# A change to a kernel

A Trainium2 kernel in raw Bass. Each change is traced through the code before it is run; then its result is given, and at the end why.

## The inputs

From the reference program:

~~~python
D_MODEL = 2048
BATCH = 1
SEQ = 512
DEPTH = 1
NORM_EPS = 1e-6
SSD_D_INNER = D_MODEL
SSD_HEAD_DIM = 64
SSD_N_HEADS = SSD_D_INNER // SSD_HEAD_DIM
SSD_D_STATE = 128
SSD_N_GROUPS = 8
SSD_CONV_WIDTH = 4
SSD_CONV_DIM = SSD_D_INNER + 2 * SSD_N_GROUPS * SSD_D_STATE
SSD_CHUNK = 128
HG_D = D_MODEL
HG_N_HEADS = 16
HG_K_DIM = HG_D // HG_N_HEADS
HG_V_DIM = HG_D // HG_N_HEADS
HG_KEY_TOTAL = HG_N_HEADS * HG_K_DIM
HG_VAL_TOTAL = HG_N_HEADS * HG_V_DIM
HG_CHUNK = 64
PEER_HEADS = 8
PEER_N_KEYS = 128
PEER_N_EXPERTS = PEER_N_KEYS * PEER_N_KEYS
PEER_TOPK = 16
PEER_D_QUERY = 256
PEER_D_HALF = PEER_D_QUERY // 2
PEER_TOKEN_BLOCK = 128
IN_SIZES = (SSD_D_INNER, SSD_CONV_DIM, SSD_N_HEADS, HG_KEY_TOTAL, HG_KEY_TOTAL, HG_VAL_TOTAL, HG_D, D_MODEL, D_MODEL)
IN_DIM = SSD_D_INNER + SSD_CONV_DIM + SSD_N_HEADS + 2 * HG_KEY_TOTAL + HG_VAL_TOTAL + HG_D + 2 * D_MODEL
kernel_name = 'hybrid_ssd_hgrn2_peer_block'
_drawn_inputs = setup_inputs
def setup_inputs(seed: int = 0) -> dict:
    key = jax.random.key(seed)
    ks = jax.random.split(key, 24)
    f32 = jnp.float32
    nrm = lambda k, shp, sc: jax.random.normal(k, shp, f32) * sc
    dt0 = jnp.exp(jax.random.uniform(ks[5], (DEPTH, SSD_N_HEADS), f32, np.log(1e-3), np.log(1e-1)))
    return {
        'x': jax.random.normal(ks[0], (BATCH, SEQ, D_MODEL), f32),
        'norm_mix_w': 1.0 + nrm(ks[1], (DEPTH, D_MODEL), 0.02),
        'w_in': nrm(ks[2], (DEPTH, D_MODEL, IN_DIM), D_MODEL ** -0.5),
        'ssd_conv_w': nrm(ks[3], (DEPTH, SSD_CONV_WIDTH, SSD_CONV_DIM), SSD_CONV_WIDTH ** -0.5),
        'ssd_conv_b': nrm(ks[4], (DEPTH, SSD_CONV_DIM), 0.02),
        'ssd_dt_bias': dt0 + jnp.log(-jnp.expm1(-dt0)),
        'ssd_a_log': jnp.log(jax.random.uniform(ks[6], (DEPTH, SSD_N_HEADS), f32, 1.0, 16.0)),
        'ssd_d': 1.0 + nrm(ks[7], (DEPTH, SSD_N_HEADS), 0.1),
        'ssd_norm_w': 1.0 + nrm(ks[8], (DEPTH, SSD_D_INNER), 0.02),
        'hg_lb': nrm(ks[9], (DEPTH + 1, HG_KEY_TOTAL), 0.1),
        'hg_norm_w': 1.0 + nrm(ks[10], (DEPTH, HG_V_DIM), 0.02),
        'w_ssd_br': nrm(ks[11], (DEPTH, SSD_D_INNER, D_MODEL), SSD_D_INNER ** -0.5),
        'w_hg_br': nrm(ks[12], (DEPTH, HG_D, D_MODEL), HG_D ** -0.5),
        'w_out': nrm(ks[13], (DEPTH, D_MODEL, D_MODEL), D_MODEL ** -0.5),
        'norm_ffn_w': 1.0 + nrm(ks[14], (DEPTH, D_MODEL), 0.02),
        'peer_w_q': nrm(ks[15], (DEPTH, D_MODEL, PEER_HEADS * PEER_D_QUERY), D_MODEL ** -0.5),
        'peer_sub_keys': nrm(ks[16], (DEPTH, PEER_HEADS, 2, PEER_N_KEYS, PEER_D_HALF), PEER_D_HALF ** -0.5),
        'peer_u': nrm(ks[17], (DEPTH, PEER_N_EXPERTS, D_MODEL), D_MODEL ** -0.5),
        'peer_v': nrm(ks[18], (DEPTH, PEER_N_EXPERTS, D_MODEL), PEER_HEADS ** -0.5),
        'final_norm_w': 1.0 + nrm(ks[19], (D_MODEL,), 0.02),
    }
def setup_inputs(seed=0):
    import zlib
    import numpy as np
    out = dict(_drawn_inputs(seed))
    spreads = {}
    factors = {'ssd_norm_w': 31.002,
     'hg_lb': 5.271,
     'hg_norm_w': 44.831,
     'final_norm_w': 24.684,
     'norm_ffn_w': 16.513}
    for name, (base, spread) in spreads.items():
        noise = np.random.default_rng([zlib.crc32(name.encode()), seed]).standard_normal(out[name].shape)
        drawn = base * np.exp(spread * noise) if base else spread * noise
        out[name] = __import__('jax').numpy.asarray(drawn.astype(out[name].dtype))
    for name, factor in factors.items():
        out[name] = (out[name] * factor).astype(out[name].dtype)
    return out
~~~

## The kernel

This version passes the check below. Parts that the changes do not touch are left out, as marked.

~~~python
from contextlib import ExitStack, contextmanager
import numpy as np
import concourse.bass as bass
from concourse import mybir
F32 = mybir.dt.float32
F32R = mybir.dt.float32r
U32 = mybir.dt.uint32
ALU = mybir.AluOpType
ACT = mybir.ActivationFunctionType
AX_X = mybir.AxisListType.X
EXP_LN_SET = "natural_log_exp_and_others"
EXP_TANH_SET = "exp_and_others"
P = 128
T = 512
D = 2048
KT = D // P
CH = 128
NC = T // CH
# ... lines 19 to 26 left out
HG_TILES = 4
LEVELS = 7
HALVES = [CH >> (l + 1) for l in range(LEVELS)]
PEER_HEADS = 8
KEYS = 128
TOPK = 16
GT = 32
HK = PEER_HEADS * TOPK
# ... lines 35 to 40 stand in the diff
LATE = KT - EARLY
LAG = 2
DT_FROM = 4
ts = bass.ts
ds = bass.ds
def one(ap):
    return ap.rearrange("a p n -> (a p) n")
def one_of(ap, k):
    return ap[:, ds(k, 1)].rearrange("p a n -> p (a n)")
class Chain:
    def __init__(self, engine, done):
        self.engine, self.done = engine, done
        self.start, self.at, self.per, self.turn = 0, 0, 0, 0
    def after(self, ins):
        self.at += 1
        ins.then_inc(self.done, 1)
        self.engine.wait_ge(self.done, self.turn * self.per + (self.start + self.at))
# ... lines 58 to 66 left out
        def sem(name):
            made.append(ctx.enter_context(nc.semaphore(f"{stage}_{name}")))
            return made[-1]
# ... lines 70 to 75 left out
class Weights:
    def __init__(self, nc, ctx):
        with nc.sbuf_tensor("gate_table", [P, 2 * KEYS * GT], F32, side="right") as table:
# ... lines 79 to 95 stand in the diff
        sem = lambda n: ctx.enter_context(nc.semaphore(f"ring_{n}"))
        self.raw, self.high, self.low = sb("raw", F32), sb("high", F32R), sb("low", F32R)
        self.landed = [sem("landed0"), sem("landed1")]
        self.high_ready, self.low_ready, self.used = sem("high_ready"), sem("low_ready"), sem("used")
        self.base = 0
def load_tile(sp, ring, slot, tile, n):
# ... lines 102 to 105 left out
    sp.dma_start(into, tile).then_inc(ring.landed[slot], 16)
def half_pair(tiles, first, half):
    return tiles[first, :, half * (D // 2):(half + 1) * (D // 2)].rearrange("a p d -> p a d")
def load_ahead(sp, ring, tiles, following):
    if following is not None:
        for s in range(2):
            load_tile(sp, ring, s, following[s], tiles + s)
def split_high(nc, act, ring, slot, n, pair):
    act.wait_ge(ring.landed[slot], 16 * pair + (8 * ring.base + 16))
# ... lines 115 to 143 left out
def start_stage(nc, dram, ring, x, shared, eps, rstd):
    with ExitStack() as ctx:
        sem = ctx.enter_context(semaphores(nc, "start"))
        squares = ctx.enter_context(nc.sbuf_tensor("start_squares", [P, KT, T], F32))
        mean = ctx.enter_context(nc.psum_tensor("start_mean", [P, T], F32))
        landed = [sem(f"landed{q}") for q in range(4)]
# ... lines 150 to 154 left out
        def _(sp):
            for q in range(4):
                sl = slice(q * QUARTER, (q + 1) * QUARTER)
                sp.dma_start(x[:, sl], dram["x_t"][:, sl]).then_inc(landed[q], 16)
                if q == 0:
                    sp.dma_start(shared["ones"][:], dram["ones"]).then_inc(ones_landed, 16)
            for s in range(2):
                sp.dma_start(ring.raw[:, s], dram["w_ssd"][s]).then_inc(ring.landed[s], 16)
# ... lines 163 to 167 left out
        def _(act):
            nc.scalar.preload_act_table_set(EXP_LN_SET)
            for q in range(4):
                act.wait_ge(landed[q], 16)
# ... lines 172 to 175 left out
            nc.scalar.activation(rstd, mean[:], ACT.Ln, bias=eps[:], scale=1.0 / D).then_inc(logged, 1)
# ... lines 177 to 189 left out
        def _(dve):
            nc.vector.memset(eps[:], EPS).then_inc(eps_ready, 1)
            for q in range(4):
# ... lines 193 to 195 left out
                nc.vector.tensor_tensor(squares[:, first], squares[:, first], squares[:, second],
                                        ALU.add).then_inc(paired, 1)
            dve.wait_ge(ring.landed[0], 16)
# ... lines 199 to 202 left out
def ssd_stage(nc, dram, ring, h, const, streams, norm_mix_w, in_rstd, y_out, gates_out, following):
    G = SSD_GROUPS
    with ExitStack() as ctx:
        sb = lambda n, s, dt=F32: ctx.enter_context(nc.sbuf_tensor(f"sb_ssd_{n}", s, dt))
        ps = lambda n, s: ctx.enter_context(nc.psum_tensor(f"ssd_{n}", s, F32))
        sem = ctx.enter_context(semaphores(nc, "ssd"))
# ... lines 209 to 282 left out
        def _(sp):
# ... lines 284 to 288 left out
            def store(f):
                sp.wait_ge(y_ready, f + 1)
                for t in range(2):
                    sp.dma_start(one(y_out[ds(2 * f + t, 1)]), y_norm[:, t]).then_inc(y_stored, 16)
# ... lines 293 to 302 left out
                load_tile(sp, ring, i % 2, dram["w_mix_s"][2 * (LATE + i)], G * SSD_TILES + i)
# ... lines 304 to 396 left out
        def _(pe):
# ... lines 398 to 423 left out
            def turn(dst, src, done):
# ... lines 425 to 427 left out
                last.then_inc(done, 1)
# ... lines 429 to 516 left out
        def _(dve):
# ... lines 518 to 534 left out
            def time_steps():
# ... lines 536 to 542 left out
                v.tensor_scalar(dtw[:], dte[:], 1.0, None, ALU.add).then_inc(dt_ln, 1)
# ... lines 544 to 568 left out
            def sigmoid(u, s):
                dve.wait_ge(tanh_done, SSD_TILES * u + s + 1)
                v.tensor_scalar(sig[:, s], half_tanh[:, s % 2], 1.0, 0.5, ALU.add, ALU.mult).then_inc(sig_done, 1)
# ... lines 572 to 586 left out
            def next_state(p, c):
# ... lines 588 to 591 left out
                else:
                    chain.after(v.tensor_tensor(state[:], state[:],
                                                chunk_dec[:].unsqueeze(2).to_broadcast([P, HPG, HD]), ALU.mult))
                    v.tensor_tensor(state[:], state[:], new, ALU.add).then_inc(state_ready, 1)
# ... lines 596 to 675 left out
                body(u, True, True, True)
            chain.leave(G - 2)
# ... lines 678 to 684 stand in the diff
        sb = lambda n, s, dt=F32: ctx.enter_context(nc.sbuf_tensor(f"sb_hg_{n}", s, dt))
        ps = lambda n, s: ctx.enter_context(nc.psum_tensor(f"hg_{n}", s, F32))
        sem = ctx.enter_context(semaphores(nc, "hg"))
        mask = sb("mask", [P, LEVELS + 1, CH])
# ... lines 689 to 705 left out
        masked = sb("masked", [P, LEVELS + 1, CH])
        probs = sb("probs", [P, 2, CH])
# ... lines 708 to 712 left out
        ps_lev = ps("ps_lev", [P, LEVELS + 1, CH])
        ps_o = ps("ps_o", [P, T])
# ... lines 715 to 720 stand in the diff
        f_exp, q_tanh, g_tanh, f_ready, f_log, b_ready = (
            sem(n) for n in ("f_exp", "q_tanh", "g_tanh", "f_ready", "f_log", "b_ready"))
# ... lines 723 to 741 left out
        def _(sp):
            sp.dma_start(mask[:], dram["level_mask"]).then_inc(consts, 16)
            sp.dma_start(lb_in[:], dram["hg_lb"]).then_inc(consts, 16)
# ... lines 745 to 765 stand in the diff
            nc.scalar.preload_act_table_set(EXP_LN_SET)
            act.wait_ge(lb_step, 1)
            nc.scalar.activation(lb_in[:], lb_in[:], ACT.Exp).then_inc(lb_step, 1)
            def body(u, proj, comp, fin):
                p, e = u - 1, u - 2
                def next_high(s):
                    n = HG_TILES * u + s
# ... lines 773 to 780 left out
                if proj:
                    act.wait_ge(ring.used, ring.base + HG_TILES * u + 3)
# ... lines 783 to 788 left out
                    act.wait_ge(ring.used, ring.base + HG_TILES * u + 4)
# ... lines 790 to 803 left out
                if proj:
                    next_high(3)
                    act.wait_ge(ring.used, ring.base + HG_TILES * u + 6)
                    act.wait_ge(acc_read, HG_TILES * u + 4)
# ... lines 808 to 817 left out
        def _(pe):
# ... lines 819 to 843 left out
            def body(u, proj, comp, fin):
# ... lines 845 to 857 left out
                if fin:
                    pe.wait_ge(squared, e + 1)
                    nc.tensor.matmul(ps_k[:], const["ones"], o_sq[:], start=True, stop=True).then_inc(summed, 1)
                if comp:
                    pe.wait_ge(lev_ready, p + 2)
                    pe.wait_ge(acc_read, HG_TILES * p + 5)
# ... lines 864 to 888 left out
            with pe.Fori(2, H) as u:
                body(u, True, True, True)
            body(H, False, True, True)
            body(H + 1, False, False, True)
        @block.vector
        def _(dve):
# ... lines 895 to 897 left out
            vec.nop().then_inc(a_read, 1)
            vec.nop().then_inc(o_weighed, 1)
# ... lines 900 to 905 stand in the diff
            chain.after(vec.tensor_tensor(lb_max[:], lb_in[:, 0], lb_in[:, 1], ALU.max))
            vec.tensor_tensor(lb_in[:], lb_in[:], lb_max[:].unsqueeze(1).to_broadcast([P, 2, KT]),
                              ALU.subtract).then_inc(lb_step, 1)
            dve.wait_ge(lb_step, 2)
            chain.after(vec.tensor_tensor(lb_max[:], lb_in[:, 0], lb_in[:, 1], ALU.add))
            chain.after(vec.reciprocal(lb_max[:], lb_max[:]))
            chain.after(vec.tensor_tensor(lb[:, 0], lb_in[:, 0], lb_max[:], ALU.mult))
            chain.after(vec.tensor_scalar(lb[:, 1], lb[:, 0], -1.0, 1.0, ALU.mult, ALU.add))
            def low(u, s):
                slot, n = s % 2, HG_TILES * u + s
# ... lines 916 to 918 left out
            def take_f(u):
                dve.wait_ge(f_exp, u + 1)
                vec.tensor_scalar(sg[:], f[:], 1.0, None, ALU.add).then_inc(acc_read, 1)
                dve.wait_ge(acc_read, HG_TILES * u + 3)
                chain.after(vec.reciprocal(sg[:], sg[:]))
                vec.tensor_scalar(f[:], sg[:], lb[:, 1, ds(u, 1)], lb[:, 0, ds(u, 1)],
                                  ALU.mult, ALU.add).then_inc(f_ready, 1)
# ... lines 926 to 934 left out
            def twice_swish(dst, src, tanh_done, value, taken):
                dve.wait_ge(tanh_done, value)
                vec.scalar_tensor_tensor(dst[:], sg[:], 1.0, src[:], ALU.add, ALU.mult).then_inc(acc_read, 1)
                dve.wait_ge(acc_read, taken)
            def take_probs(p, c):
# ... lines 940 to 944 left out
                vec.tensor_reduce(probs[:, c % 2], masked[:].rearrange("p l t -> p t l"), AX_X,
                                  ALU.add).then_inc(probs_ready, 1)
            def next_state(p, c):
# ... lines 948 to 950 left out
                else:
                    vec.scalar_tensor_tensor(state[:], state[:], k_end[:, c:c + 1], ps_state[:],
                                             ALU.mult, ALU.add).then_inc(state_ready, 1)
# ... lines 954 to 1045 left out
def mix_stage(nc, name, w, ring, h, y_src, prior, dst, following, gates=None, split=None):
    with ExitStack() as ctx:
        sb = lambda n, s, dt=F32: ctx.enter_context(nc.sbuf_tensor(f"sb_{name}_{n}", s, dt))
        ps = lambda n, s: ctx.enter_context(nc.psum_tensor(f"{name}_{n}", s, F32))
        sem = ctx.enter_context(semaphores(nc, name))
# ... lines 1051 to 1056 left out
        gate = sb("gate", [P, T])
        mixed = sb("mixed", [P, T])
        before = sb("before", [P, T])
# ... lines 1060 to 1071 left out
        def _(sp):
# ... lines 1073 to 1077 left out
            def load_prior(n):
                if prior is not None:
                    sp.dma_start(before[:], one(prior[ds(n, 1)])).then_inc(before_landed, 16)
            def store(n):
                sp.wait_ge(mixed_ready, n + 1)
                sp.dma_start(one(dst[ds(n, 1)]), mixed[:]).then_inc(stored, 16)
            def load_late(sp):
                for n in range(late, KT):
                    load_tile(sp, ring, n % 2, w[2 * n + 1], n + late)
                    sp.wait_ge(gate_ready, n + 1)
                    sp.dma_start(before[:], gates[n - late]).then_inc(before_landed, 16)
# ... lines 1089 to 1120 left out
        def _(act):
# ... lines 1122 to 1130 left out
            def mixed_high(i):
                count = min(2, KT - 1 - 2 * i)
# ... lines 1133 to 1177 left out
        def _(dve):
# ... lines 1179 to 1185 left out
            def mixed_low(i):
                count = min(2, KT - 1 - 2 * i)
# ... lines 1188 to 1191 left out
            def late_body(n):
                dve.wait_ge(before_landed, 16 * (n - late) + 16)
                dve.wait_ge(mixed_ready, n)
                nc.vector.tensor_scalar(gate[:], before[:], 1.0, 0.5, ALU.add, ALU.mult).then_inc(gate_ready, 1)
# ... lines 1196 to 1198 left out
                nc.vector.tensor_tensor(mixed[:], acc[n % 2][:], gate[:], ALU.mult).then_inc(mixed_ready, 1)
            def body(n, first, last=False):
# ... lines 1201 to 1203 left out
                nc.vector.tensor_scalar(gate[:], half_tanh[:], 1.0, 0.5, ALU.add, ALU.mult).then_inc(gate_ready, 1)
# ... lines 1205 to 1214 left out
                else:
                    chain.after(product_done)
                    dve.wait_ge(before_landed, 16 * n + 16)
                    nc.vector.tensor_tensor(mixed[:], mixed[:], before[:], ALU.add).then_inc(mixed_ready, 1)
# ... lines 1219 to 1232 left out
def out_stage(nc, dram, ring, m, x_mid, x_tok, rstd, const, following):
    with ExitStack() as ctx:
        sb = lambda n, s, dt=F32: ctx.enter_context(nc.sbuf_tensor(f"sb_out_{n}", s, dt))
        sem = ctx.enter_context(semaphores(nc, "out"))
        m_high, m_low = m
        acc = [ctx.enter_context(nc.psum_tensor(f"out_acc{i}", [P, T], F32)) for i in range(2)]
        x_landed, added = sem("x_landed"), sem("added")
# ... lines 1240 to 1249 left out
        def _(sp):
            sp.dma_start(x_mid[:], dram["x_t"]).then_inc(x_landed, 16)
            def store(n, slot):
                sp.wait_ge(turn_read, n + 3)
                sp.dma_start(x_tok[:, :, ds(P * n, P)], tok[:, slot]).then_inc(tok_stored[slot], 16)
# ... lines 1255 to 1269 left out
        def _(act):
# ... lines 1271 to 1273 left out
            def square_of(n, slot):
                act.wait_ge(added, n + 3)
# ... lines 1276 to 1298 left out
            nc.scalar.activation(rstd, mean[:], ACT.Ln, bias=const["eps"], scale=1.0 / D).then_inc(logged, 1)
# ... lines 1300 to 1303 left out
        def _(pe):
            nc.tensor.nop().then_inc(summed, 2)
            def turn(n, slot):
                pe.wait_ge(added, n + 3)
# ... lines 1308 to 1311 left out
            def project(n, slot):
                pe.wait_ge(ring.low_ready, ring.base + n + 1)
                pe.wait_ge(added, n + 1)
# ... lines 1315 to 1331 left out
        def _(dve):
            nc.vector.nop().then_inc(added, 2)
            dve.wait_ge(x_landed, 16)
            with dve.Fori(0, KT // 2) as i:
                for s in range(2):
                    dve.wait_ge(ring.used, ring.base + 2 * i + (s + 3))
                    x = x_mid[:, ds(2 * i + s, 1)].rearrange("p a t -> p (a t)")
                    nc.vector.tensor_tensor(x, x, acc[s][:], ALU.add).then_inc(added, 1)
    ring.base += KT
def gather(pool, rows, table, row_of, k, slot):
    return pool.indirect_dma_start(rows[0:OWN, slot], None, table,
                                   bass.IndirectOffsetOnAxis(ap=row_of[0:OWN, k:k + 1], axis=0))
def route_stage(nc, dram, ring, h, x, norm_w, rstd, const, scratch, row_of, weight, weights, following):
    with ExitStack() as ctx:
        sb = lambda n, s, dt=F32: ctx.enter_context(nc.sbuf_tensor(f"sb_rt_{n}", s, dt))
        ps = lambda n, s: ctx.enter_context(nc.psum_tensor(f"rt_{n}", s, F32))
        sem = ctx.enter_context(semaphores(nc, "rt"))
        HEADS = PEER_HEADS
        FIRST = 4 * HEADS
        BEFORE = 2 * HEADS
        PAIRS = (KEYS - BEFORE) // 2
# ... lines 1353 to 1360 stand in the diff
        table = weights.table[:].rearrange("p (b j t) -> p b j t", b=2, j=KEYS)
# ... lines 1362 to 1370 stand in the diff
        rows = x.rearrange("p (s a) t -> p s (a t)", s=SLOTS)
        dot = sb("dot", [P, SLOTS])
        dots = sb("dots", [P, HK])
        spare = weights.table[:]
        at = [0]
        def carve(*shape):
            n = int(np.prod(shape))
            at[0] += n
            assert at[0] <= 2 * KEYS * GT
            names = "abcde"[:len(shape)]
            return spare[:, at[0] - n:at[0]].rearrange(
                f"p ({' '.join(names)}) -> p {' '.join(names)}", **dict(zip(names, shape)))
        keys = carve(KT, KEYS)
        query = carve(2, T)
        score = carve(2, NC, KEYS)
        top = carve(2, NC, TOPK)
        top_at = carve(2, NC, TOPK).bitcast(U32)
        top_key = carve(2, NC, TOPK)
        pair = carve(NC, TOPK, TOPK)
        best_at = carve(NC, TOPK).bitcast(U32)
        half_at = carve(NC, TOPK).bitcast(U32)
        half_pos = carve(NC, TOPK)
        hit = pair
# ... lines 1394 to 1399 stand in the diff
        acc_read = sem("acc_read")
        score_done = sem("score_done")
# ... lines 1402 to 1407 left out
        placed = sem("placed")
        made = sem("made")
        taken = sem("taken")
# ... lines 1411 to 1416 stand in the diff
        dot_kept = sem("dot_kept")
        own_gelu = sem("own_gelu")
        v_landed, v_weighted, v_split = sem("v_landed"), sem("v_weighted"), sem("v_split")
        block = ctx.enter_context(nc.Block())
        @block.sync
        def _(sp):
            for half in range(2):
# ... lines 1424 to 1429 stand in the diff
                load_tile(sp, ring, slot, one(dram["u_tiles"][ds(key, 1)]), n)
            def store(n, key, s):
                sp.wait_ge(acc_read, n + 3)
                sp.dma_start(one(scratch["gelu"][ds(key, 1)]), gelu[:, s]).then_inc(gelu_stored[s], 16)
# ... lines 1434 to 1460 left out
            def gate_block(blk, buf):
                with sp.Fori(0, BLOCK_TURNS) as j:
                    turn(blk * BLOCK_TURNS + j + FREE_PAIRS)
                sp.wait_ge(taken, blk * (GT // GROUP) + (GT // GROUP + BANKS))
                sp.dma_start(scratch["gates"][ds(blk, 1)].rearrange("b i j t -> (b i) j t"),
                             table[:, buf]).then_inc(table_stored, 16)
            with sp.Fori(0, BLOCKS // 2) as b2:
                for buf in range(2):
                    gate_block(2 * b2 + buf, buf)
# ... lines 1470 to 1475 stand in the diff
            turn(PAIRS - 2, 1)
            load_ahead(sp, ring, FIRST + 2 * PAIRS, following)
            turn(PAIRS - 1, 0)
            for s in range(2):
                sp.wait_ge(gelu_stored[s], 16 * (KEYS // 2 + 1))
        @block.gpsimd
        def _(pool):
# ... lines 1483 to 1492 stand in the diff
            for k in range(KT):
                act.wait_ge(x_scaled, k + 1)
# ... lines 1495 to 1497 left out
            def activate(n, s, turns):
                act.wait_ge(ring.used, ring.base + n + 3)
                act.wait_ge(gelu_stored[s], 16 * turns + 16)
                nc.scalar.activation(gelu[:, s], acc[s][:, 0:REST], ACT.Gelu).then_inc(acc_read, 1)
# ... lines 1502 to 1514 left out
            for i in range(FREE_PAIRS):
                if i == EXP_AFTER:
                    act.wait_ge(exp_in, 1)
                    nc.scalar.activation(best, best, ACT.Exp).then_inc(exp_done, 1)
                pair(i)
            def ones_of(i, b):
                if b == 0:
                    act.wait_ge(placed, 1)
                act.wait_ge(ones_at, BANKS * i + b)
# ... lines 1524 to 1527 left out
                act.wait_ge(distanced, BANKS * i + (b + 1))
                act.wait_ge(made, BANKS * i + (b + 3))
                nc.scalar.activation(hot2[:, b % 2], far[:], ACT.Relu, bias=const["ones"][:, 0:1],
                                     scale=-1.0).then_inc(ones_at, 1)
            def gate_block(blk, buf):
                act.wait_ge(table_stored, 16 * blk + 16)
                with act.Fori(0, BLOCK_TURNS) as j:
                    i = blk * BLOCK_TURNS + j
                    for s in range(2):
# ... lines 1537 to 1540 left out
                        for b in range(s * BANKS // 2, (s + 1) * BANKS // 2):
                            act.wait_ge(made, BANKS * i + (b + 1 + BANKS))
                            nc.scalar.activation(
                                table[:, buf, :, ds((j * BANKS + b) * GROUP, GROUP)].rearrange("p j t -> p t j"),
                                ps_gate[b][:].rearrange("p (t j) -> p t j", t=GROUP), ACT.Copy).then_inc(taken, 1)
# ... lines 1546 to 1553 left out
            act.wait_ge(dot_kept, HK + SLOTS)
            nc.scalar.activation(dots[0:OWN], dots[0:OWN], ACT.Gelu).then_inc(own_gelu, 1)
        @block.tensor
        def _(pe):
# ... lines 1558 to 1609 left out
            with pe.Fori(0, GATE_PAIRS) as i:
                for s in range(2):
                    project(2 * i + (FIRST + 2 * FREE_PAIRS + s), s)
                    for b in range(s * BANKS // 2, (s + 1) * BANKS // 2):
                        pe.wait_ge(hot_ready, BANKS * i + (b + 1))
                        pe.wait_ge(ones_at, BANKS * i + (b + 1))
                        pe.wait_ge(taken, BANKS * i + (b + 1))
# ... lines 1617 to 1624 left out
        def _(dve):
# ... lines 1626 to 1629 left out
            vec.nop().then_inc(made, BANKS)
            vec.nop().then_inc(taken, BANKS)
# ... lines 1632 to 1652 left out
            for head in range(PEER_HEADS):
                for s in range(2):
                    dve.wait_ge(score_done, 2 * head + s + 3)
                    vec.tensor_copy(score[:, s], ps_score[s][:]).then_inc(score_read, 1)
                    dve.wait_ge(score_read, 2 * head + s + 3)
# ... lines 1658 to 1664 left out
                for half, (op, by) in enumerate(((ALU.logical_shift_right, 4), (ALU.bitwise_and, TOPK - 1))):
                    chain.after(vec.tensor_scalar(half_at, best_at, by, None, op))
                    chain.after(vec.tensor_copy(half_pos, half_at))
                    chain.after(vec.tensor_tensor(
                        hit, half_pos.unsqueeze(3).to_broadcast(full),
                        count[:, 0:TOPK].unsqueeze(1).unsqueeze(1).to_broadcast(full), ALU.is_equal))
                    chain.after(vec.tensor_tensor(hit, hit, top_key[:, half].unsqueeze(2).to_broadcast(full),
                                                  ALU.mult))
                    chain.after(vec.tensor_reduce(chosen[:, half, :, head], hit, AX_X, ALU.add))
            flat = best.rearrange("p c h k -> p (c h) k")
            of_rows = total.rearrange("p c h -> p (c h)").unsqueeze(2).to_broadcast([P, NC * PEER_HEADS, TOPK])
            chain.after(vec.tensor_copy(total, best[:, :, :, 0]))
            vec.tensor_tensor(flat, flat, of_rows, ALU.subtract).then_inc(exp_in, 1)
            dve.wait_ge(exp_done, 1)
            chain.after(vec.tensor_reduce(total, best, AX_X, ALU.add))
            chain.after(vec.reciprocal(total, total))
            vec.tensor_tensor(flat, flat, of_rows, ALU.mult).then_inc(gates_ready, 1)
            first_at = [chosen[0:OWN, half, 0].rearrange("p h k -> p (h k)") for half in range(2)]
            chain.after(vec.scalar_tensor_tensor(dots[0:OWN], first_at[1], float(KEYS), first_at[0],
                                                 ALU.mult, ALU.add))
            vec.tensor_copy(row_of[0:OWN], dots[0:OWN]).then_inc(own_ready, 1)
# ... lines 1686 to 1694 stand in the diff
                vec.tensor_tensor_reduce(rows[0:OWN, slot], rows[0:OWN, slot], h_tok[0:OWN], 1.0, 0.0,
                                         ALU.mult, ALU.add, dot[0:OWN, slot:slot + 1]).then_inc(dotted, 1)
                dve.wait_ge(dotted, k + (1 + SLOTS))
                vec.tensor_copy(dots[0:OWN, ds(k, 1)], dot[0:OWN, slot:slot + 1]).then_inc(dot_kept, 1)
            def hot_rows(i, b):
                dve.wait_ge(made, BANKS * i + (b + 3))
                for g in range(GROUP):
                    t = (i * BANKS + b) * GROUP + (OWN + g)
                    ins = vec.tensor_scalar(hot1[:, b % 2, g], count[:], place[:, 0, ds(t, 1)], gate[:, ds(t, 1)],
# ... lines 1704 to 1710 left out
            with dve.Fori(0, GATE_PAIRS // 2) as i:
# ... lines 1712 to 1720 left out
                    take_dot(4 * i + (2 * q + 1), 2 * q + 1, i)
            late = FIRST + 2 * FREE_PAIRS + 2 * GATE_PAIRS + 1
# ... lines 1723 to 1729 stand in the diff
                    dve.wait_ge(v_split, 1)
                    vec.tensor_tensor(weights.low0, weights.w, weights.high0.bitcast(F32), ALU.subtract)
                done, following_dots = (min(HK, dots_from + j + j // 2), min(HK, dots_from + j + 1 + (j + 1) // 2))
                for k in range(done, following_dots):
                    take_dot(k, k % SLOTS, k // SLOTS)
            dve.wait_ge(own_gelu, 1)
            vec.tensor_tensor(weight[0:OWN], weight[0:OWN], dots[0:OWN], ALU.mult)
    ring.base += KT + KEYS
def output_stage(nc, dram, ring, x_tok, const, scratch, row_of, weight, weights, out):
    with ExitStack() as ctx:
        sb = lambda n, s, dt=F32: ctx.enter_context(nc.sbuf_tensor(f"sb_op_{n}", s, dt))
        sem = ctx.enter_context(semaphores(nc, "op"))
        GROUP = VGROUP
        N = KEYS // GROUP
        BANKS = 8
        BLOCKS = REST // CH
# ... lines 1746 to 1761 left out
        norm_landed, in_landed = sem("norm_landed"), sem("in_landed")
# ... lines 1763 to 1779 left out
        def _(sp):
# ... lines 1781 to 1786 left out
            for i in range(2):
                sl = slice(i * HALF, (i + 1) * HALF)
                sp.dma_start(x_tok[:, :, sl], scratch["x_tok"][:, :, sl]).then_inc(x_landed[i], 16)
# ... lines 1790 to 1799 left out
            for i, c in enumerate(FINISH):
                for half in range(2):
                    sp.wait_ge(out_ready, 2 * i + half + 1)
                    sl = slice(half * HALF, (half + 1) * HALF)
                    sp.dma_start(out[:, c, sl], x_tok[:, c, sl]).then_inc(out_stored, 16)
# ... lines 1805 to 1812 left out
        def _(act):
            def high(g, s):
                act.wait_ge(ring.landed[s % 2], 32 * g + (8 * ring.base + 16 * (s // 2) + 16))
# ... lines 1816 to 1835 left out
            for i, c in enumerate(FINISH):
                act.wait_ge(sums_ready, i + 1)
                nc.scalar.activation(rstd[:, c:c + 1], sums[:, c, 0:1], ACT.Ln, bias=const["eps"],
                                     scale=1.0 / D).then_inc(logged, 1)
# ... lines 1840 to 1865 left out
        def _(dve):
            vec = nc.vector
            chain = Chain(dve, vec_done)
            vec.nop().then_inc(out_added, BANKS)
            vec.nop().then_inc(summed, 4)
            def add_rows(k, slot, turn):
                dve.wait_ge(gathered[slot], 16 * turn + 16)
                dve.wait_ge(summed, k + 4)
                vec.scalar_tensor_tensor(x_tok[0:OWN, 0], rows[0:OWN, slot], weight[0:OWN, ds(k, 1)],
                                         x_tok[0:OWN, 0], ALU.mult, ALU.add).then_inc(summed, 1)
            def low(n, slot):
                dve.wait_ge(ring.high_ready, ring.base + n + 1)
# ... lines 1878 to 1884 stand in the diff
                vec.tensor_tensor(w_low[buf], w, w_high[buf].bitcast(F32), ALU.subtract).then_inc(w_ready, 1)
            def add_output(g, half, i, buf):
# ... lines 1887 to 1891 left out
                x = x_tok[:, 1 + i // 2, at:at + T]
                vec.tensor_tensor(x, x, ps_out[(2 * OUTS * buf + OUTS * half + i) % BANKS][:],
                                  ALU.add).then_inc(out_added, 1)
# ... lines 1895 to 1928 left out
            def sum_of(c):
                vec.tensor_tensor(sums[:, c, 0:1], sums[:, c, 0:1], sums[:, c, 1:2], ALU.add).then_inc(sums_ready, 1)
# ... lines 1931 to 1951 left out
            dve.wait_ge(summed, HK + 4)
            dve.wait_ge(out_added, 2 * OUTS * last + (OUTS + BANKS))
# ... lines 1954 to 1958 left out
            dve.wait_ge(out_added, 2 * OUTS * last + (OUTS + BANKS + 2))
# ... lines 1960 to 1963 left out
            dve.wait_ge(out_added, 2 * OUTS * last + (OUTS + BANKS + 4))
# ... lines 1965 to 1971 left out
            dve.wait_ge(out_added, 2 * OUTS * last + (2 * OUTS + BANKS))
# ... lines 1973 to 1976 left out
def peer_front(nc, dram, ring, h, const, vecs, scratch, row_of, weight, later):
    following = [half_pair(dram["v_tiles"], slice(2 * s, 2 * s + 2), 0) for s in range(2)]
    with ExitStack() as tmp:
# ... lines 1980 to 1983 left out
        route_stage(nc, dram, ring, h, x_mid[:], vecs["norm_ffn_w"], rstd[:], const, scratch, row_of, weight, weights,
                    following)
    return weights
def peer_back(nc, dram, ring, const, scratch, row_of, weight, weights, out):
    with ExitStack() as ctx:
        x_tok = ctx.enter_context(nc.sbuf_tensor("x_tok_back", [P, NC, D], F32))
        output_stage(nc, dram, ring, x_tok, const, scratch, row_of, weight, weights, out)
SHAPES = {
    "x_t": [P, KT, T], "norm_mix_w": [P, KT], "norm_ffn_w": [P, KT], "final_norm_w": [P, D],
    "w_ssd": [SSD_GROUPS * SSD_TILES, P, D], "w_dt": [P, KT, SSD_HEADS],
    "w_hg": [HG_HEADS * HG_TILES, P, D],
    "w_mix_s": [2 * KT, P, D], "w_mix_h": [2 * KT, P, D], "w_out": [KT, P, D], "w_query": [KT, P, D],
    "u_tiles": [KEYS, P, D], "v_tiles": [KEYS, P, D],
    "u_rows": [KEYS * KEYS, D],
    "conv_w": [P, SSD_GROUPS * 4 * (CONV + 1)], "dt_bias": [P, SSD_HEADS], "a_log": [P, SSD_HEADS],
# ... lines 1999 to 2005 stand in the diff
    out = nc.dram_tensor("out_tok", [NC, P, D], F32, kind="ExternalOutput").ap().rearrange("c p d -> p c d")
    y_ssd = nc.dram_tensor("y_ssd", [KT, P, T], F32).ap()
    gates_s = nc.dram_tensor("gates_s", [EARLY, P, T], F32).ap()
    y_hg = nc.dram_tensor("y_hg", [KT, P, T], F32).ap()
# ... lines 2010 to 2016 stand in the diff
        row_of, weight = sb("row_of", [P, HK], U32), sb("own_weight", [P, HK])
        dram["v_rows"] = dram["v_tiles"].rearrange("a p n -> (a p) n")
        with ExitStack() as rings:
            ring = Ring(nc, rings)
            later = ctx.enter_context(ExitStack())
            with ExitStack() as products:
                h = [products.enter_context(nc.sbuf_tensor(f"h_{n}", [P, KT, T], F32R)) for n in ("high", "low")]
                with ExitStack() as tmp:
                    streams = tmp.enter_context(nc.sbuf_tensor("streams", [P, 3 * SSD_TILES, T], F32))
# ... lines 2026 to 2032 stand in the diff
            peer_back(nc, dram, ring, const, scratch, row_of[:], weight[:], weights, out)
def constants(nc, ctx):
    sb = lambda n, s: ctx.enter_context(nc.sbuf_tensor(n, s, F32))
# ... lines 2036 to 2038 left out
    const = {n: shared[n][:] for n in ("ident", "ones", "later", "upto")}
    const["eps"] = eps[:]
    return const, eps, {n: shared[n] for n in ("norm_mix_w", "norm_ffn_w")}, shared
def tiles_of(w):
    n = w.shape[1] // P
    return w.reshape(KT, P, n, P).transpose(2, 1, 0, 3).reshape(n, P, D)
def columns(v):
    return v.reshape(KT, P).T
def laid_out(inp):
    a = {k: np.asarray(v) for k, v in inp.items()}
# ... lines 2049 to 2062 left out
    r["w_mix_s"] = np.stack([gs, tiles_of(a["w_ssd_br"][0])], 1).reshape(-1, P, D)
# ... lines 2064 to 2068 left out
    r["v_tiles"] = a["peer_v"][0].reshape(KEYS, KEYS, D).transpose(1, 0, 2)
    cw = np.concatenate([a["ssd_conv_w"][0], a["ssd_conv_b"][0][None]], 0)
    r["conv_w"] = cw.reshape(CONV + 1, -1, P)[:, order].transpose(2, 1, 0).reshape(P, -1)
    r["dt_bias"] = np.broadcast_to(a["ssd_dt_bias"][0], (P, SSD_HEADS))
    r["a_log"] = np.broadcast_to(a["ssd_a_log"][0], (P, SSD_HEADS))
    r["ssd_d"] = columns(np.repeat(a["ssd_d"][0], HD))
    r["hg_lb"] = a["hg_lb"].reshape(2, KT, P).transpose(2, 0, 1)
    r["hg_norm_w"] = a["hg_norm_w"][0][:, None]
    r["sub_keys"] = a["peer_sub_keys"][0].reshape(KT, KEYS, P).transpose(2, 0, 1)
    i = np.arange(P)
    r["ident"] = np.eye(P, dtype=np.float32)
    r["ones"] = np.ones((P, P), np.float32)
    r["later"] = (i[:, None] > i[None]).astype(np.float32)
    r["upto"] = (i[:, None] <= i[None]).astype(np.float32)
    s, t = i[:, None], i[None]
# ... lines 2084 to 2089 stand in the diff
    from concourse.bass_utils import run_bass_kernel_spmd
    nc = bacc.Bacc("TRN2", target_bir_lowering=False, num_devices=1)
    program(nc)
    got = run_bass_kernel_spmd(nc, [laid_out(inputs)], core_ids=[0]).results[0]["out_tok"]
    return np.ascontiguousarray(got.reshape(T, D))[None]
~~~

## The check

Each version is built for the chip and then run in the instruction-level simulator with its race detector on. The run must end, and the outputs must be finite and agree with the reference within bounds. A version can fail by a data race, a semaphore race, a deadlock, NaN or inf, wrong values, a read of memory that it has not written, or a refusal by the build. The simulator fills memory that was never written with NaN and refuses most reads of bytes that still belong to an earlier tile.

## Change 1, to the kernel above

~~~diff
--- before.py
+++ after.py
@@ -35,6 +35,7 @@
 PIECE = 4
 OWN = CH
 REST = T - OWN
+MADE = REST - CH
 VGROUP = 4
 NEG = -3.0e38
 EARLY = 8
@@ -79,17 +80,19 @@
             self.table = table
         sb = lambda n, s, dt=F32: ctx.enter_context(nc.sbuf_tensor(f"weights_{n}", s, dt, side="right"))[:]
         self.gelu, self.w = sb("gelu", [P, VGROUP, REST]), sb("w", [P, VGROUP, REST])
-        self.gate = sb("gate", [P, REST // GT, VGROUP, GT])
+        self.gate = sb("gate", [P, MADE // GT, VGROUP, GT])
+        self.gate_added = sb("gate_added", [P, VGROUP, CH])
         self.high0, self.low0 = sb("high0", [P, VGROUP, REST], F32R), sb("low0", [P, VGROUP, REST], F32R)
     def load(self, sp, scratch, g, landed):
         sp.dma_start(self.gelu, scratch["gelu"][ds(VGROUP * g, VGROUP)].rearrange("a p t -> p a t")
                      ).then_inc(landed, 16)
         sp.dma_start(self.gate, scratch["gates"][:, :, ds(VGROUP * g, VGROUP)].rearrange("b i j t -> i b j t")
                      ).then_inc(landed, 16)
+        sp.dma_start(self.gate_added, scratch["gates_added"][:, ds(VGROUP * g, VGROUP)]).then_inc(landed, 16)
     def weigh(self, vec):
-        by_block = lambda x: x.rearrange("p j (b t) -> p j b t", t=GT)
-        return vec.tensor_tensor(by_block(self.w), by_block(self.gelu), self.gate.rearrange("p b j t -> p j b t"),
-                                 ALU.mult)
+        by_block = lambda x: x[:, :, 0:MADE].rearrange("p j (b t) -> p j b t", t=GT)
+        vec.tensor_tensor(by_block(self.w), by_block(self.gelu), self.gate.rearrange("p b j t -> p j b t"), ALU.mult)
+        return vec.tensor_tensor(self.w[:, :, MADE:REST], self.gelu[:, :, MADE:REST], self.gate_added, ALU.mult)
 class Ring:
     def __init__(self, nc, ctx):
         sb = lambda n, dt: ctx.enter_context(nc.sbuf_tensor(f"ring_{n}", [P, 2, D], dt))
@@ -678,7 +681,7 @@
             body(G, False, True, True)
             body(G + 1, False, False, True)
     ring.base += G * SSD_TILES + EARLY
-def hg_stage(nc, dram, ring, h, const, y_out, following):
+def hg_stage(nc, dram, ring, h, const, y_out, added, following):
     H = HG_HEADS
     L7, L8, LK, LQ = LEVELS, LEVELS + 1, LEVELS + 2, LEVELS + 3
     with ExitStack() as ctx:
@@ -715,6 +718,8 @@
         ps_state = ps("ps_state", [P, P])
         ps_v = ps("ps_v", [P, T])
         ps_k = ps("ps_k", [P, T])
+        zeros = sb("zeros", [P, T])
+        zeros_made, zeroed = sem("zeros_made"), sem("zeroed")
         consts = sem("consts")
         lb_step = sem("lb_step")
         acc_read = sem("acc_read")
@@ -745,21 +750,33 @@
             sp.dma_start(norm_w[:], dram["hg_norm_w"]).then_inc(o_stored, 16)
             for s in range(2, HG_TILES):
                 load_tile(sp, ring, s % 2, dram["w_hg"][s], s)
+            runs = added.rearrange("i j t -> i (j t)").rearrange("i (n w) -> i n w", w=T)
+            RUNS = KEYS * CH // T // H
+            def zero(u):
+                sp.dma_start(runs[:, ds(RUNS * u, RUNS)], zeros[:].unsqueeze(1).to_broadcast([P, RUNS, T])
+                             ).then_inc(zeroed, 16)
             def store(p):
                 sp.wait_ge(o_ready, p + 2)
                 sp.dma_start(one(y_out[ds(p, 1)]), o_norm[:]).then_inc(o_stored, 16)
+            sp.wait_ge(zeros_made, 1)
             for n in range(HG_TILES, 3 * HG_TILES):
                 load_tile(sp, ring, n % 2, dram["w_hg"][n], n)
+                if n % HG_TILES == 1:
+                    zero(n // HG_TILES - 1)
             with sp.Fori(3, H) as u:
                 for s in range(HG_TILES):
                     n = HG_TILES * u + s
                     load_tile(sp, ring, s % 2, one(dram["w_hg"][ds(n, 1)]), n)
                     if s == 1:
                         store(u - 3)
+                    if s == 2:
+                        zero(u - 1)
+            zero(H - 1)
             load_ahead(sp, ring, H * HG_TILES, following)
             for p in range(H - 3, H):
                 store(p)
             sp.wait_ge(o_stored, 16 + 16 * H)
+            sp.wait_ge(zeroed, 16 * H)
         @block.scalar
         def _(act):
             chain = Chain(act, act_done)
@@ -900,6 +917,7 @@
             vec.nop().then_inc(o_ready, 1)
             vec.nop().then_inc(lev_ready, 1)
             vec.memset(eps4[:], 4.0 * EPS)
+            vec.memset(zeros[:], 0.0).then_inc(zeros_made, 1)
             dve.wait_ge(consts, 32)
             dve.wait_ge(o_stored, 16)
             chain.after(vec.tensor_scalar(norm_w[:], norm_w[:], 0.5, None, ALU.mult))
@@ -1353,8 +1371,8 @@
         GROUP = 4
         BANKS = 4
         BLOCK_TURNS = GT // GROUP // BANKS
-        GATE_PAIRS = REST // GROUP // BANKS
-        BLOCKS = REST // GT
+        GATE_PAIRS = MADE // GROUP // BANKS
+        BLOCKS = MADE // GT
         FREE_PAIRS, EXP_AFTER = 3, 2
         SLOTS = 4
         LATE_PAIRS = PAIRS - FREE_PAIRS - GATE_PAIRS
@@ -1362,9 +1380,12 @@
         hot1 = sb("hot1", [P, 2, GROUP, KEYS])
         hot2 = sb("hot2", [P, 2, GROUP, KEYS])
         far = sb("far", [P, GROUP, KEYS])
-        place = sb("place", [P, 2, T])
+        place = sb("place", [P, 2, OWN + MADE])
         gate = rstd
         gelu = sb("gelu", [P, 2, REST])
+        added_gate = sb("added_gate", [P, HK])
+        added_at = sb("added_at", [P, HK], U32)
+        token = sb("token", [P, 1])
         count = sb("count", [P, P])
         ident = sb("ident", [P, P], F32R)
         h_tok = sb("h_tok", [P, D])
@@ -1394,6 +1415,7 @@
         best = carve(NC, PEER_HEADS, TOPK)
         total = carve(NC, PEER_HEADS)
         chosen = carve(2, NC, PEER_HEADS, TOPK)
+        added_place = carve(HK)
         acc = [ps(f"acc{i}", [P, T]) for i in range(2)]
         ps_score = [ps(f"score{i}", [P, NC, KEYS]) for i in range(2)]
         ps_gate = [ps(f"gate{i}", [P, T]) for i in range(BANKS)]
@@ -1411,6 +1433,8 @@
         table_stored = sem("table_stored")
         ident_ready, h_turned, h_taken = sem("ident_ready"), sem("h_turned"), sem("h_taken")
         own_ready = sem("own_ready")
+        token_landed, added_ready = sem("token_landed"), sem("added_ready")
+        added = [sem(f"added{i}") for i in range(PEER_HEADS)]
         x_scaled, x_high, x_low = sem("x_scaled"), sem("x_high"), sem("x_low")
         gathered = [sem(f"gathered{i}") for i in range(SLOTS)]
         dotted = sem("dotted")
@@ -1424,6 +1448,7 @@
                 a, b = slice(half * KT // 2, (half + 1) * KT // 2), slice(half * P // 2, (half + 1) * P // 2)
                 sp.dma_start(keys[:, a], dram["sub_keys"][:, a]).then_inc(table_stored, 16)
                 sp.dma_start(count[:, b], dram["count"][:, b]).then_inc(gelu_stored[half], 16)
+            sp.dma_start(token[:], dram["token"]).then_inc(token_landed, 16)
             def load_query(n, head, s):
                 load_tile(sp, ring, s, one(dram["w_query"][ds(2 * head + s, 1)]), n)
             def load_keys(n, key, slot):
@@ -1470,6 +1495,8 @@
             with sp.Fori(FREE_PAIRS + GATE_PAIRS, PAIRS - 2) as i:
                 turn(i)
             sp.wait_ge(table_stored, 16 * (BLOCKS + 2))
+            for done in added:
+                sp.wait_ge(done, 16 * TOPK)
             for s in range(2):
                 sp.wait_ge(gelu_stored[s], 16 * (VGROUP // 2 + 1))
             weights.load(sp, scratch, 0, v_landed)
@@ -1483,10 +1510,20 @@
             def fetch(k):
                 pool.wait_ge(dotted, k + 1)
                 gather(pool, rows, dram["u_rows"], row_of, k, k % SLOTS).then_inc(gathered[k % SLOTS], 16)
+            def add_gates(e):
+                head = e // TOPK
+                if e % TOPK == 0 and head > 0:
+                    pool.wait_ge(added[head - 1], 16 * TOPK)
+                pool.indirect_dma_start(scratch["gates_added"].rearrange("i j (t a) -> (i j t) a", a=1),
+                                        bass.IndirectOffsetOnAxis(ap=added_at[:, e:e + 1], axis=0),
+                                        added_gate[:, e:e + 1], None, compute_op=ALU.add).then_inc(added[head], 16)
             split_low_all(nc, pool, ring, FIRST + 2 * FREE_PAIRS)
             pool.wait_ge(own_ready, 1)
             for k in range(HK):
                 fetch(k)
+                if k == 0:
+                    pool.wait_ge(added_ready, 1)
+                add_gates(k)
         @block.scalar
         def _(act):
             nc.scalar.activation(ident[:], const["ident"], ACT.Copy).then_inc(ident_ready, 1)
@@ -1686,9 +1723,16 @@
             dve.wait_ge(gates_ready, 1)
             chain.after(vec.tensor_copy(weight[0:OWN], best[0:OWN, 0].rearrange("p h k -> p (h k)")))
             dve.wait_ge(turned, 1)
-            vec.tensor_copy(place[:, 0], ps_gate[0][:])
-            vec.tensor_scalar(place[:, 1], ps_gate[1][:], -1.0, None, ALU.mult).then_inc(placed, 1)
+            vec.tensor_copy(place[:, 0], ps_gate[0][:, 0:OWN + MADE])
+            vec.tensor_scalar(place[:, 1], ps_gate[1][:, 0:OWN + MADE], -1.0, None, ALU.mult).then_inc(placed, 1)
             chain.after(vec.tensor_copy(gate[:], ps_gate[2][:]))
+            last_chunk = lambda x: x[:, NC - 1].rearrange("p h k -> p (h k)")
+            vec.tensor_copy(added_gate[:], last_chunk(best))
+            chain.after(vec.scalar_tensor_tensor(added_place, last_chunk(chosen[:, 0]), float(KEYS),
+                                                 last_chunk(chosen[:, 1]), ALU.mult, ALU.add))
+            dve.wait_ge(token_landed, 16)
+            chain.after(vec.tensor_scalar(added_place, added_place, float(CH), token[:, 0:1], ALU.mult, ALU.add))
+            vec.tensor_copy(added_at[:], added_place).then_inc(added_ready, 1)
             def take_dot(k, slot, turn):
                 dve.wait_ge(gathered[slot], 16 * turn + 16)
                 dve.wait_ge(dot_kept, k + 1)
@@ -1723,7 +1767,7 @@
             dots_from = 2 * GATE_PAIRS
             for j in range(2 * LATE_PAIRS):
                 if j == 2 * LATE_PAIRS - 2:
-                    dve.wait_ge(v_landed, 32)
+                    dve.wait_ge(v_landed, 48)
                     weights.weigh(vec).then_inc(v_weighted, 1)
                 low(late + j, (j + 1) % 2)
                 if j == 2 * LATE_PAIRS - 2:
@@ -1878,7 +1922,7 @@
                 vec.tensor_tensor(v_low[slot], ring.raw[:, slot % 2], v_high[slot].bitcast(F32),
                                   ALU.subtract).then_inc(ring.low_ready, 1)
             def weigh(g):
-                dve.wait_ge(in_landed, 32 * g)
+                dve.wait_ge(in_landed, 48 * g)
                 weights.weigh(vec).then_inc(weighted, 1)
             def weights_low(g, buf):
                 dve.wait_ge(w_split, g)
@@ -1999,7 +2043,7 @@
     "ssd_d": [P, KT], "ssd_norm_w": [P, KT], "hg_lb": [P, 2, KT], "hg_norm_w": [P, 1],
     "sub_keys": [P, KT, KEYS],
     "ident": [P, P], "ones": [P, P], "later": [P, P], "upto": [P, P], "level_mask": [P, LEVELS + 1, P],
-    "count": [P, P],
+    "count": [P, P], "token": [P, 1],
 }
 def program(nc):
     dram = {n: nc.dram_tensor(n, s, F32, kind="ExternalInput").ap() for n, s in SHAPES.items()}
@@ -2010,7 +2054,7 @@
     mix_s = nc.dram_tensor("mix_s", [KT, P, T], F32).ap()
     mix = nc.dram_tensor("mix", [KT, P, T], F32).ap()
     scratch = {n: nc.dram_tensor(n, s, F32).ap() for n, s in (
-        ("gates", [REST // GT, P, KEYS, GT]), ("gelu", [KEYS, P, REST]), ("x_tok", [P, NC, D]))}
+        ("gates", [MADE // GT, P, KEYS, GT]), ("gates_added", [KEYS, KEYS, CH]), ("gelu", [KEYS, P, REST]), ("x_tok", [P, NC, D]))}
     with ExitStack() as ctx:
         sb = lambda n, s, dt=F32: ctx.enter_context(nc.sbuf_tensor(n, s, dt))
         const, eps, vecs, shared = constants(nc, ctx)
@@ -2026,7 +2070,7 @@
                     rstd = tmp.enter_context(nc.sbuf_tensor("in_rstd", [P, T], F32))
                     start_stage(nc, dram, ring, streams[:, 0:KT], shared, eps, rstd[:])
                     ssd_stage(nc, dram, ring, h, const, streams, vecs["norm_mix_w"], rstd, y_ssd, gates_s, dram["w_hg"])
-                hg_stage(nc, dram, ring, h, const, y_hg, dram["w_mix_s"])
+                hg_stage(nc, dram, ring, h, const, y_hg, scratch["gates_added"], dram["w_mix_s"])
                 mix_stage(nc, "mix_s", dram["w_mix_s"], ring, h, y_ssd, None, mix_s, dram["w_mix_h"], gates=gates_s)
                 mix_stage(nc, "mix_h", dram["w_mix_h"], ring, h, y_hg, mix_s, mix, dram["w_out"], split=h)
                 weights = peer_front(nc, dram, ring, h, const, vecs, scratch, row_of[:], weight[:], later)
@@ -2084,6 +2128,7 @@
     levels = [(s // (2 * w) == t // (2 * w)) & (s // w % 2 == 0) & (t // w % 2 == 1) for w in HALVES]
     r["level_mask"] = np.stack(levels + [s == t], 1).astype(np.float32)
     r["count"] = np.broadcast_to(i.astype(np.float32), (P, P))
+    r["token"] = i[:, None].astype(np.float32)
     return {n: np.ascontiguousarray(r[n]) for n in SHAPES}
 def kernel(**inputs):
     import concourse.bacc as bacc
~~~

### Trace

1. The diff, in order.
 - `MADE = REST - CH` = 256 is added.
 - `Weights`: `gate` shrinks to [P, 8, 4, 32], `gate_added` [P, 4, 128] appears, `load` makes three DMAs, and `weigh` makes two multiplies.
 - `hg_stage`: `zeros` [P, 512], `zeros_made`, `zeroed`, and sixteen stores of zeros into `gates_added`.
 - `route_stage` constants: `GATE_PAIRS` and `BLOCKS` come from `MADE`. `place` is cut, and `added_gate`, `added_at`, `token` and the carved `added_place` are new.
 - Route semaphores: `token_landed`, `added_ready` and eight `added`.
 - Route SP: the token load, and waits on `added` before `weights.load`.
 - Pool: `add_gates`, an indirect accumulating scatter after each fetch.
 - Route DVE: shorter copies to `place`, then the gate values and indices. `v_landed` is awaited at 48.
 - Output stage: `in_landed` is awaited at `48 * g`.
 - The DRAM shapes, the `token` input and the argument passing change.

2. Who fills `gates_added` first? `runs` is [128, 32, 512] and `RUNS` = 128·128/512/16 = 2. In the plain loop n=5 gives zero(0) and n=9 gives zero(1). In the Fori, u=3 gives zero(2), u=9 gives zero(8) and u=15 gives zero(14). `zero(H - 1)` is zero(15). Runs 0..31 are each written once. SP waits `zeroed` at 256, which is sixteen increments of 16, all of them. The source is written by the memset that raises `zeros_made`, which SP awaits before its first zero. That memset precedes every DVE data wait printed after it, so SP's early wait closes no cycle. The accumulate is in a later stage, after SP's wait and the intervening blocks.

3. Loop counts. `GATE_PAIRS` = 256/16 = 16, `BLOCKS` = 8 and `BLOCK_TURNS` = 2, so 8·2 = 16 turns. `sp.Fori(0, BLOCKS // 2)` makes 4 trips of two blocks. `table_stored` ends at 32 + 8·16 = 160 = 16·(8+2), as awaited. `hot_rows` takes t = (i·4+b)·4 + 128 + g: first 128, middle (i=8, b=0, g=0) 256, last 252+128+3 = 383. `place` has 384 columns, so the last index fits.

4. Dots. The gate loop makes 8 trips of four, 32 dots, which is `dots_from`. `LATE_PAIRS` = 56−3−16 = 37, so j runs 0..73. `following_dots` at j=0 is 33, at j=40 is 32+41+20 = 93, and it reaches 128 at j=63 (32+64+32). Every dot is taken before the `own_gelu` wait. `late` stays odd relative to even `FIRST`, and slot (j+1)%2 matches it.

5. Does SP's new wait on `added` deadlock? add_gates(127) follows fetch(127), which needs `dotted` 128. With four initial counts this is 124 dots. At j=61 the bound is 32+62+31 = 125, so DVE must reach low(late+61), tile FIRST+100. SP has finished `turn` through i=53 before it waits. The body of `turn` is left out, but pair 53 already covers tiles up to FIRST+107, seven ahead. The weigh at j=72 comes after SP's wait and load, and fetch(127) does not need j=72. The cycle is absent.

6. Can Pool stall at `added_ready`? DVE raises it after `gates_ready`, `turned` and `token_landed`. Pool has finished `split_low_all` by then, and no printed DVE wait before that point needs a gather. The token DMA has its own semaphore, with total 16. Closed.

7. Indices. `added_place` = chosen0·128 + chosen1, then ·128 + token. The maximum is 16383·128+127 = 2097151. The Trainium skill says Vector arithmetic is fp32 and exact below 2^24, so it is exact. The flattened table is (i j t), size 2097152, so the last index is inside. Does key 0 belong to i? `v_rows` is j·128+i and the own row is chosen1·128+chosen0, so chosen0 is i. The loaded gate puts i on partitions, then j and t. They agree. The values are `best` of chunk 3 with tokens on partitions, and `gates_ready` was awaited after normalisation.

8. Do accumulates collide? Each DMA has 128 different t, so no repeated index inside one. The skill's DMA page warns that an accumulate reads and later writes with nothing holding the bytes, so overlapping DMAs need a semaphore. Within a head the 16 selected pairs of a token are distinct experts, so the bytes differ. Across heads, e=16 waits `added[0]` at 256, and e=112 waits `added[6]` at 256. Each total is exactly 16·16, so no partial count can meet the wait. Whether the race detector sees true addresses for in-flight scatters is not shown. The actual bytes are disjoint. Pool issues the accumulate, as the page requires.

9. Ordering of sources. `added_gate` is written without an increment, but a later DVE instruction raises `added_ready`, with chained waits between that cover it. `added_place` passes from one step to the next through `chain.after`. `added_at` carries the increment itself. None is rewritten.

10. Carve total: 2048+1024+1024+3·128+1024+3·64+512+32+1024+128 = 7392, under 8192. ACT later overwrites the table, but only after `made`, which needs PE and the DVE hot rows issued after these reads.

11. Space in the route, bytes. Ring 49152, h 65536, x_mid 32768, table 32768: 180224. hot1, hot2, far 10240; place 3072; gelu 3072; added_gate and added_at 1024; token 4; count and ident 1024; h_tok 8192; dot and dots 528; rstd 2048; four constants 2048; eps and vectors 132; row_of and weight 1024. The sum is 212632 against about 212,800. Growth is 4 bytes (−1024+1024+4), tight but inside even if padded to 32. `Weights` reuses the table's space: 4·6144+4096+2048 = 30720, as before. In the hg stage `streams` is already released, so 2 KiB more is small.

12. `weigh`: columns 0..255 come from `gate` and 256..383 from `gate_added`, all of `w`. The increment is on the second multiply; the first precedes it on the FIFO engine. `by_block` on the slice is p, j, b, t, three free dims, as `gate` already had. Three DMAs give 48 in the route and 48·g in the output. SP reads `gates_added` only after all eight `added` are complete.

13. Weighing. No fault follows from the printed lines. The riskiest access is the unordered group of sixteen accumulates into one DRAM tensor; distinct experts within a head, plus `pool.wait_ge(added[head - 1], 16 * TOPK)`, close it by address. The forecast is a pass, with remaining risk in a detector that takes the scatter as touching the whole tensor, and in the tight space.

Verdict before the run: it passes the check (chance of passing: 80 in 100).

### Result

The version passed the check. It also gave the right result on a Trainium2 chip.

## Why change 1 passed

A near version failed with a data race:

~~~text
RaceCondition: Single-core race (core 0)
READ(gate_table) without proper synchronization with prior op WRITE(sb_rt_h_tok) which is DVE instruction #1757, but this READ is only synchronized with DVE instructions through #1753.
Prior Instruction I-10537 : DVE TensorCopy out=[dt.float32@sb_rt_h_tok_set+1536:[[2048, 128], [1, 512]]] in=[dt.float32@rt_gate3_set:[[512, 128], [1, 512]]]  update:S[rt_h_taken]++1
[cut]
~~~

From that version to this one:

~~~diff
--- before.py
+++ after.py
@@ -1381,9 +1381,8 @@
         hot2 = sb("hot2", [P, 2, GROUP, KEYS])
         far = sb("far", [P, GROUP, KEYS])
-        place = sb("place", [P, 2, T])
+        place = sb("place", [P, 2, OWN + MADE])
         gate = rstd
         gelu = sb("gelu", [P, 2, REST])
         added_gate = sb("added_gate", [P, HK])
-        added_place = sb("added_place", [P, HK])
         added_at = sb("added_at", [P, HK], U32)
         token = sb("token", [P, 1])
@@ -1417,4 +1416,5 @@
         total = carve(NC, PEER_HEADS)
         chosen = carve(2, NC, PEER_HEADS, TOPK)
+        added_place = carve(HK)
         acc = [ps(f"acc{i}", [P, T]) for i in range(2)]
         ps_score = [ps(f"score{i}", [P, NC, KEYS]) for i in range(2)]
@@ -1724,14 +1724,14 @@
             chain.after(vec.tensor_copy(weight[0:OWN], best[0:OWN, 0].rearrange("p h k -> p (h k)")))
             dve.wait_ge(turned, 1)
-            vec.tensor_copy(place[:, 0], ps_gate[0][:])
-            vec.tensor_scalar(place[:, 1], ps_gate[1][:], -1.0, None, ALU.mult).then_inc(placed, 1)
+            vec.tensor_copy(place[:, 0], ps_gate[0][:, 0:OWN + MADE])
+            vec.tensor_scalar(place[:, 1], ps_gate[1][:, 0:OWN + MADE], -1.0, None, ALU.mult).then_inc(placed, 1)
             chain.after(vec.tensor_copy(gate[:], ps_gate[2][:]))
             last_chunk = lambda x: x[:, NC - 1].rearrange("p h k -> p (h k)")
             vec.tensor_copy(added_gate[:], last_chunk(best))
-            chain.after(vec.scalar_tensor_tensor(added_place[:], last_chunk(chosen[:, 0]), float(KEYS),
+            chain.after(vec.scalar_tensor_tensor(added_place, last_chunk(chosen[:, 0]), float(KEYS),
                                                  last_chunk(chosen[:, 1]), ALU.mult, ALU.add))
             dve.wait_ge(token_landed, 16)
-            chain.after(vec.tensor_scalar(added_place[:], added_place[:], float(CH), token[:, 0:1], ALU.mult, ALU.add))
-            vec.tensor_copy(added_at[:], added_place[:]).then_inc(added_ready, 1)
+            chain.after(vec.tensor_scalar(added_place, added_place, float(CH), token[:, 0:1], ALU.mult, ALU.add))
+            vec.tensor_copy(added_at[:], added_place).then_inc(added_ready, 1)
             def take_dot(k, slot, turn):
                 dve.wait_ge(gathered[slot], 16 * turn + 16)
~~~

The narrowest margin is SBUF space in the route stage. Step 11's list recounts to 212632 bytes per partition, against about 212,800 (the Trainium skill's approximate usable figure is 208 KiB), leaving about 200. `place = sb("place", [P, 2, OWN + MADE])` saves 1024 bytes, and `added_place = carve(HK)` puts 512 bytes inside the gate table, whose carved total is 7392 of 8192 elements.

The near version kept `[P, 2, T]` and `sb("added_place", [P, HK])`, 1536 bytes more: 214168, or about 1,300 over. The message shows a read under the name `gate_table` conflicting with the DVE TensorCopy to `sb_rt_h_tok` at element 1536. Different tensor names conflicting point to shared bytes. `h_tok` is allocated from the left and the table has `side="right"`. After `h_tok`, `dot` and `dots` take 528 bytes, so several hundred bytes of its tail would reach the table, inside the last 512 columns that this copy writes. Some allocations are left out, so the exact overlap is likely, not shown.

The deciding rule is that left allocations must not, without proper synchronization of the two uses, reach the bytes of a right-side tensor whose handle is still used, here the gate table, which `Weights` releases at once and goes on using through `self.table`. The message implies such an overlap, and here it showed as a race, not a build refusal, because the table's allocation had already been released. The reading instruction is cut from the message.

The scatters are separately kept apart by distinct experts within a head and `pool.wait_ge(added[head - 1], 16 * TOPK)` between heads.

The trace in hindsight. Step 11 decided it: its 212632 recounts, though some allocations in the sum are left out. Step 9 is false in "None is rewritten": `tensor_scalar(added_place, added_place, ...)` writes `added_place` a second time, ordered by `chain.after`. The other numbers recount. Step 13 put the scatters ahead of the space, but the near version's run failed on space. Step 5 rested on the left-out body of `turn`. The simulator pass settles the doubt about the detector and the scatters; the separate chip run gave the right result there.

To carry over. When a change adds SBUF tensors to a nearly full stage with left and right allocations, add up all bytes still in use, a released tensor whose handle is still used included, because an overlap with such a tensor can surface as a race between two differently named tensors.
